# A change to a kernel

A Trainium2 kernel in raw Bass. Each change is traced through the code before it is run; then its result is given, and at the end why.

## The inputs

From the reference program:

~~~python
D_MODEL = 1024
BATCH = 1
SEQ = 256
DEPTH = 2
BRANCH_WIDTH = 512
N_BRANCHES = 3
SWA_Q_HEADS = 8
SWA_KV_HEADS = 2
SWA_GROUP = SWA_Q_HEADS // SWA_KV_HEADS
SWA_HEAD_DIM = BRANCH_WIDTH // SWA_Q_HEADS
WINDOW = 128
N_BUCKETS = 32
MAX_DISTANCE = 128
CONV_CHANNELS = BRANCH_WIDTH
CONV_WIDTH = 31
MLA_HEADS = 8
MLA_Q_RANK = 256
MLA_KV_RANK = 128
MLA_NOPE_DIM = 64
MLA_ROPE_DIM = 32
MLA_V_DIM = BRANCH_WIDTH // MLA_HEADS
ROPE_THETA = 10000.0
Q_BLOCK = 128
D_FF = 4 * D_MODEL
EPS = 1e-6
NEG_INF = -1e30
IN_SPLIT_SIZES = (
    SWA_Q_HEADS * SWA_HEAD_DIM,
    SWA_KV_HEADS * SWA_HEAD_DIM,
    SWA_KV_HEADS * SWA_HEAD_DIM,
    2 * CONV_CHANNELS,
    MLA_Q_RANK,
    MLA_KV_RANK,
    MLA_ROPE_DIM,
    N_BRANCHES * D_MODEL,
)
IN_COLS = sum(IN_SPLIT_SIZES)
IN_SPLIT_POINTS = tuple(sum(IN_SPLIT_SIZES[: i + 1]) for i in range(len(IN_SPLIT_SIZES) - 1))
DEPTH_2 = 1
GRID_W = 64
CTX_LEN = 256
H_RET = 4
RET_DK = 128
RET_DV = 128
RET_W = H_RET * RET_DV
def setup_inputs(seed=0):
    out = dict(first_inputs(seed))
    for name, value in second_inputs(seed + 1).items():
        if name != "x":
            out[name + "_2"] = value
    return out
def setup_inputs(seed=0):
    import zlib
    import numpy as np
    out = dict(_drawn_inputs(seed))
    spreads = {}
    factors = {'swa_sinks': 5.902,
     'g_q_norm': 4.025,
     'g_kv_norm': 3.303,
     'b_conv_ln': 3.579,
     'norm_mix_post_2': 4.203,
     'norm_ffn_post_2': 6.246,
     'gdn_a_log_2': 2.812,
     'ret_gn_w_2': 4.008,
     'gdn_norm_w_2': 4.677}
    for name, (base, spread) in spreads.items():
        noise = np.random.default_rng([zlib.crc32(name.encode()), seed]).standard_normal(out[name].shape)
        drawn = base * np.exp(spread * noise) if base else spread * noise
        out[name] = jnp.asarray(drawn.astype(out[name].dtype))
    for name, factor in factors.items():
        out[name] = (out[name] * factor).astype(out[name].dtype)
    return out
~~~

## The kernel

This version passes the check below. Parts that the changes do not touch are left out, as marked.

~~~python
from contextlib import ExitStack
import numpy as np
import concourse.bass as bass
import concourse.mybir as mybir
ALU = mybir.AluOpType
ACT = mybir.ActivationFunctionType
AX = mybir.AxisListType
F32 = mybir.dt.float32
I32 = mybir.dt.int32
F32R = mybir.dt.float32r
P = 128
D = 1024
T = 256
KT = D // P
# ... lines 15 to 17 left out
HEADS = 8
# ... lines 19 to 27 left out
RH = 4
C = 128
EXPERTS = 64
# ... lines 31 to 81 left out
CP = {}
# ... lines 83 to 92 left out
def tables():
# ... lines 94 to 125 left out
    inv = (np.float32(10000.0) ** (-np.arange(32, dtype=np.float32) / np.float32(32))).astype(np.float32)
# ... lines 127 to 140 left out
def build(nc, stream, experts, params_once, params_layer, consts, positions, ctx_t, x_t, small, wt_rows, out):
    with ExitStack() as ctx:
# ... lines 143 to 146 left out
        ps = ctx.enter_context(nc.psum_tensor("ps", [P, 8, 512], F32))
# ... lines 148 to 152 left out
        xT = sb("xT", [P, KT, T])
# ... lines 154 to 158 left out
        modT = sb("modT", [P, 48, 2])
        def carve(at_, *dims):
            n = int(np.prod(dims))
            v = arena[:, at_:at_ + n]
            if len(dims) == 1:
                return v
            names = "abc"[:len(dims)]
            return v.rearrange(f"p ({' '.join(names)}) -> p {' '.join(names)}", **dict(zip(names, dims)))
# ... lines 167 to 197 left out
        bias = sb("bias", [P, HEADS, 384])
# ... lines 199 to 219 left out
        def T_(name, n=None, start=0):
            return cst[:, CP[name] + start:CP[name] + start + n]
# ... lines 222 to 301 left out
        MOD_FIRST, MIX_FIRST = 4, 6
# ... lines 303 to 323 left out
        def copy_bias_tile(act, i):
            act.wait_ge(s_bf, i + 1)
            nc.scalar.copy(bias_tile(i), ps[:, 2 + i, :]).then_inc(s_bc, 1)
# ... lines 327 to 340 left out
        def load_bias(sp):
            sp.wait_ge(s_bs, 16 * 6 * QG)
            sp.dma_start(bias[:, :, :], bias_rows).then_inc(s_bl, 16)
        c2 = carve(0, CP_COLS - CP_FIRST)
        hT = carve(2820, KT, 2 * T)
# ... lines 346 to 352 left out
        gkT = carve(19244, RH, 2 * T)
        gqT = carve(21292, RH, T)
        gkt = carve(22316, 4, RH, C)
        gvt = carve(24364, 4, RH, C)
# ... lines 357 to 365 left out
        buf = [[carve(12036 + 3072 * d + 512 * n, RH, C) for n in range(6)] for d in range(2)]
        AT, MT, X, XT, U, PT = range(6)
        state = [carve(18180 + 512 * d, RH, C) for d in range(2)]
        r_prev = [[carve(12036 + 512 * (2 * d + s), RH, C) for s in range(2)] for d in range(2)]
        r_ks = [carve(14084, RH, C), hT[:, 4:8, 0:C]]
        r_qs = [carve(14596, RH, T), carve(15620, RH, T)]
        r_dm = carve(16644, RH, C)
# ... lines 373 to 379 stand in the diff
        mo = carve(16132, KT, T)
        oh = carve(18180, 2, RH, C)
        stat3 = carve(8964, 2 * T)
        h2T = carve(2820, KT, T)
# ... lines 384 to 415 left out
        part = [work[0:EXPERTS, 612 + n:613 + n] for n in range(4)]
# ... lines 417 to 428 left out
        def C2(name, n=C, start=0):
            o = CP[name] - CP_FIRST + start
            return c2[:, o:o + n]
        la = sm[:, 0:32].rearrange("p (t c) -> p t c", t=4)
        beta = sm[:, 32:64].rearrange("p (t c) -> p t c", t=4)
# ... lines 434 to 443 left out
        gpost = sm[:, 224:232]
        gffn = sm[:, 232:240]
# ... lines 446 to 449 left out
        be = [sm[:, 328 + 4 * d:332 + 4 * d] for d in range(2)]
        ksc = sm[:, 336:340]
        tmp_b = sm[:, 340:372].rearrange("p (t c) -> p t c", t=4)
        STEPS = [(q, s) for q in range(2) for s in range(2)]
        def tile_of(q, s, d):
            return 2 * q + (s if d == 0 else 1 - s)
        RET_STEPS = [(q, s, d) for q, s in STEPS[:3] for d in range(2)]
        F2 = ["fin", "cnorm", "m0", "xnorm"] + [f"m{i}" for i in range(1, MOD_FIRST)] + ["mt0"] + [f"rk{t}" for t in range(4)] + [f"rv{t}" for t in range(4)]
        F2 += [f"gk{h}" for h in range(4)] + [f"gv{h}" for h in range(4)] + ["gab"]
        F2 += ["rq2", "rq3", "gqA", "gqB", "m4", "m5"] + [f"l2k{h}" for h in range(4)] + ["m6", "m7", "l2qA", "l2qB", "mt1"]
        F2 += ["m8", "m9", "m10", "m11", "mt2", "rkv000", "rkv001", "krT2", "krT3", "rkv010", "rkv011", "qrT2", "qrT3", "rkv100", "rkv101"]
# ... lines 461 to 478 stand in the diff
        full2 = [sem(f"result_full_{b}") for b in range(8)]
        free2 = [sem(f"result_free_{b}") for b in range(8)]
        events = {name: sem(name) for name in (
            "squares", "modulated", "unit_squares", "heads_ready",
# ... lines 483 to 522 left out
        def E_(name):
            return events[name]
        def b2(name):
            return F2_AT[name] % 8
        def bank2(name, *dims):
            v = ps[:, b2(name), :]
            return v if not dims else v.rearrange("p (a b) -> p a b", a=dims[0])
        def room(pe, name):
            if F2_AT[name] >= 8:
                pe.wait_ge(free2[b2(name)], F2_AT[name] // 8)
        def got(eng, name):
            eng.wait_ge(full2[b2(name)], F2_AT[name] // 8 + 1)
        def read(eng, name):
            eng.sem_inc(free2[b2(name)], 1)
        def over(a, shape):
            return a.broadcast_to(shape)
        def heads_col(a, n=C):
            return a.rearrange("p (h o) -> p h o", o=1).broadcast_to([P, a.shape[1], n])
        def heads_row(a, h=RH):
            return a.rearrange("p (o n) -> p o n", o=1).broadcast_to([P, h, a.shape[1]])
        def second_tensor(pe):
# ... lines 544 to 546 left out
            def mul(o, lhs, rhs, start, stop, **kw):
                mm = nc.tensor.matmul(o, lhs, rhs, start=start, stop=stop, **kw)
                if pend and start and not stop:
                    mm.then_inc(used[pend.pop()], 1)
                return mm
            def take():
                c = chunk_at[0]
                chunk_at[0] += 1
                pe.wait_ge(landed[c % SLOTS], 16 * (c // SLOTS + 1))
                return slot_raw[c % SLOTS][:, :]
            def spent():
                assert not pend
                pend.append((chunk_at[0] - 1) % SLOTS)
            def done(mm, name):
                mm.then_inc(full2[b2(name)], 1)
            def stats(name, src, nk, n, o=0):
                room(pe, name)
                for k in range(nk):
                    mm = mul(bank2(name)[:, o:o + n], ones_m, src(k), k == 0, k == nk - 1)
                done(mm, name)
            pe.wait_ge(E_("squares"), 1)
# ... lines 568 to 585 left out
            pe.wait_ge(E_("squares"), 2)
# ... lines 587 to 589 left out
            pe.wait_ge(E_("squares"), 3)
# ... lines 591 to 594 left out
            pe.wait_ge(E_("modulated"), 1)
            for nm in ("rk", "rv"):
                w = take()
                for t in range(4):
                    room(pe, f"{nm}{t}")
                    if nm == "rk" and t == 2:
                        pe.wait_ge(E_("normed"), 2)
# ... lines 602 to 625 left out
            def features(names, w, rhs, nk, o=0):
                for i, name in enumerate(names):
                    room(pe, name)
                    for j in range(2):
                        for k in range(nk):
                            a = o + ((2 * i + j) * nk + k) * P
                            mm = mul(bank2(name, 2)[:, j, :], w[:, a:a + P], rhs(k), k == 0, k == nk - 1)
                    done(mm, name)
            xh = lambda k: hT[:, k, T:2 * T]
            features(["gqA", "gqB"], take(), xh, KT)
            spent()
            def unit_sums(names, src, first):
                for i, name in enumerate(names):
                    pe.wait_ge(E_("unit_squares"), first + i)
# ... lines 640 to 654 left out
                    mm = nc.tensor.transpose(bank2(name)[:, h * P:(h + 1) * P], src(h), T_("ident", P))
# ... lines 656 to 701 left out
            def heads4(name, lhs, rhs, more=None):
                room(pe, name)
                for h in range(4):
                    y = bank2(name)[:, h * P:(h + 1) * P]
                    mm = nc.tensor.matmul(y, lhs(h), rhs(h), start=True, stop=more is None)
# ... lines 707 to 725 stand in the diff
                        pe.wait_ge(E_("level_mask"), 2 * (7 * i + n) + d + 1)
# ... lines 727 to 732 stand in the diff
                        if n < 6:
                            heads4(f"XU{n}_{q}{s}{d}", lambda h: B[XT][:, h, :], lambda h: B[U][:, h, :])
                        heads4(f"UX{n}_{q}{s}{d}", lambda h: B[U][:, h, :], lambda h: B[XT][:, h, :])
                for d in range(2):
                    B = buf[d]
# ... lines 738 to 744 left out
                if q:
# ... lines 746 to 749 left out
                    for d in range(2):
# ... lines 751 to 753 left out
                        heads4(f"o{q}{s}{d}", lambda h: B[PT][:, h, :], lambda h: B[MT][:, h, :],
                               (lambda h: B[AT][:, h, :], lambda h: state[d][:, h, :]))
                for d in range(2):
                    B = buf[d]
# ... lines 758 to 788 stand in the diff
        def experts_tensor(pe):
            mm = nc.tensor.matmul
            ones_m = ones[:, :]
            GU, XG, Y, ACC = 0, 1, 2, 4
            def weights_in(n, k):
                return gu[n % IN_RING][:, :].rearrange("p (m k c) -> p k m c", m=4, k=KT)[:, k]
            def weights_out(n, k, half):
# ... lines 796 to 804 stand in the diff
            for t in range(2):
                for n in range(2):
                    for j in range(4):
                        z = nc.tensor.transpose(ps[:, ACC + 2 * t + n, j * P:(j + 1) * P], h2T[:, 4 * n + j, t * P:(t + 1) * P], T_("ident", P))
# ... lines 809 to 823 left out
            mm(ps[:, 3, 192:256], C2("strict_f"), sel[1], start=False, stop=True).then_inc(E_("tables_full"), 1)
            shared_in(1)
            pe.wait_ge(E_("routing"), 2)
            mm(ps[0:64, 2, 0:2], C2("strict_f")[0:64, 0:64], spare_n[0:64, :], start=True, stop=True).then_inc(E_("tables_full"), 1)
# ... lines 828 to 830 left out
                    z = nc.tensor.transpose(ps[:, t, k * P:(k + 1) * P], hid_shared[t][:, k * P:(k + 1) * P], T_("ident", P))
# ... lines 832 to 851 left out
            nc.tensor.transpose(ps[0:UNITS, 2, 0:P], table[:, 0, :], T_("ident", P)).then_inc(E_("tables_full"), 1)
# ... lines 853 to 890 left out
                    z = nc.tensor.transpose(ps[:, GU, k * P:(k + 1) * P], hid[:, k * P:(k + 1) * P], T_("ident", P))
# ... lines 892 to 936 left out
                    z = nc.tensor.transpose(ps[:, k // 2, (k % 2) * T + t * P:(k % 2) * T + (t + 1) * P], y_norm[:, t, k * P:(k + 1) * P], T_("ident", P))
# ... lines 938 to 941 left out
        def second_scalar(act):
# ... lines 943 to 948 left out
            A(sq2[:, :, 0:T], xT[:, :, :], ACT.Square).then_inc(E_("squares"), 1)
            def copy_mod(i):
# ... lines 951 to 953 left out
                nc.scalar.copy(mod_row(i), bank2(f"m{i}")).then_inc(E_("mod_rows"), 1)
                act.wait_ge(E_("mod_rows"), i + 1)
                read(act, f"m{i}")
            act.wait_ge(E_("mean_squares"), 1)
            A(stat2[:, 0:T], stat2[:, 0:T], ACT.Sqrt).then_inc(E_("roots"), 1)
            act.wait_ge(E_("loads2"), 48)
            A(sq2[:, :, T:2 * T], ctxT, ACT.Square).then_inc(E_("squares"), 1)
            act.wait_ge(E_("x_steps"), 1)
            A(sq2[:, :, 0:T], xT[:, :, :], ACT.Square).then_inc(E_("squares"), 1)
            act.wait_ge(E_("mean_squares"), 2)
            A(stat2[:, T:2 * T], stat2[:, T:2 * T], ACT.Sqrt).then_inc(E_("roots"), 1)
            copy_mod(0)
            act.wait_ge(E_("mean_squares"), 3)
            A(stat2[:, 0:T], stat2[:, 0:T], ACT.Sqrt).then_inc(E_("roots"), 1)
            for i in range(1, MOD_FIRST):
                copy_mod(i)
            act.wait_ge(E_("normed"), 1)
            for k in range(KT):
                z = A(hT[:, k, 0:T], hT[:, k, 0:T], ACT.Identity, bias=modT[:, k, 1:2], scale=gmix[:, 0, k:k + 1])
            z.then_inc(E_("modulated"), 1)
# ... lines 974 to 1008 left out
            for h in range(4):
                act.wait_ge(E_("convs"), h + 1)
                link(A(gkT[:, h, :], gkT[:, h, :], ACT.Silu))
                A(gkt[:, h, :, :].rearrange("p h d -> p (h d)"), gkT[:, h, :], ACT.Square).then_inc(E_("unit_squares"), 1)
# ... lines 1013 to 1018 left out
            for i in range(2):
                act.wait_ge(E_("convs"), 2 * i + 10)
                link(A(gqT[:, 2 * i:2 * i + 2, :], gqT[:, 2 * i:2 * i + 2, :], ACT.Silu))
                A(gvt[:, i, :, :].rearrange("p (a h) d -> p a (h d)", a=2), gqT[:, 2 * i:2 * i + 2, :], ACT.Square).then_inc(E_("unit_squares"), 1)
            copy_mod(6)
            copy_mod(7)
            for h in range(6):
                act.wait_ge(E_("mean_squares"), h + 4)
                A(l2[h], l2[h], ACT.Sqrt).then_inc(E_("roots"), 1)
# ... lines 1028 to 1061 left out
            for t in range(4):
                got(act, f"gvt{t}")
                link(nc.scalar.copy(gvt[:, t, :, :], bank2(f"gvt{t}", 4)))
                read(act, f"gvt{t}")
            act.sem_inc(E_("copied"), 1)
# ... lines 1067 to 1072 stand in the diff
                    B = buf[d]
                    act.wait_ge(E_("last"), 2 * i + d + 1)
                    A(eglast[d], glast[d], ACT.Exp)
                    link(A(etail[d], etail[d], ACT.Exp))
# ... lines 1077 to 1082 stand in the diff
                        link(nc.scalar.copy(buf[d][U], bank2(f"U{n}_{q}{s}{d}", 4)))
                        read(act, f"U{n}_{q}{s}{d}")
                        act.sem_inc(E_("u_copied"), 1)
# ... lines 1086 to 1090 left out
                for d in range(2):
                    got(act, f"v{q}{s}{d}")
                    link(nc.scalar.copy(buf[d][MT], bank2(f"v{q}{s}{d}", 4)))
                    read(act, f"v{q}{s}{d}")
                    act.sem_inc(E_("vnew"), 1)
                if q:
                    for d in range(2):
                        got(act, f"Gq{q}{s}{d}")
# ... lines 1099 to 1134 stand in the diff
            act.wait_ge(E_("tables_full"), 1)
            A(rw[:, 0, :, :], ps[:, 2, 0:P].rearrange("p (t e) -> p t e", t=2), ACT.Exp, scale=-1.0).then_inc(E_("router_exp"), 1)
            for i in range(4):
                act.wait_ge(E_("turned"), i + 1)
                nc.scalar.copy(h2_hi[i // 2][:, 512 * (i % 2):512 * (i % 2) + 512], ps[:, 4 + i, :]).then_inc(E_("h2_rounded"), 1)
            for t in range(2):
# ... lines 1141 to 1143 left out
                A(silu_g, ps[:, t, 0:256], ACT.Silu).then_inc(E_("silu_done"), 1)
            def copy_hidden(dst, bank, n):
                act.wait_ge(E_("hidden_turned"), n)
                nc.scalar.copy(dst, ps[:, bank, 0:256].rearrange("p (k s) -> p k s", k=2)).then_inc(E_("hidden_copied"), 1)
            for t in range(2):
                copy_hidden(hidT[:, t, :, :], t, t + 1)
            def copy_gathered(g, i):
                act.wait_ge(E_("gathered"), 4 * g + i + 1)
                nc.scalar.copy(xg[g % 2][:, 2 * i:2 * i + 2, :], ps[:, 1, :].rearrange("p (k s) -> p k s", k=2)).then_inc(E_("gathered_copied"), 1)
            for i in range(4):
                copy_gathered(0, i)
            for i in range(UNITS):
# ... lines 1156 to 1158 left out
                A(silu_g, ps[:, 0, 0:256], ACT.Silu).then_inc(E_("silu_done"), 1)
# ... lines 1160 to 1164 left out
                for half in range(2):
# ... lines 1166 to 1168 left out
                    nc.scalar.copy(y_hi[:, 512 * half:512 * half + 512], ps[:, 2 + half, :]).then_inc(E_("y_by_scalar"), 1)
# ... lines 1170 to 1174 left out
            z.then_inc(E_("squares"), 1)
            act.wait_ge(E_("mean_squares"), 14)
            A(y_scale, y_scale, ACT.Sqrt).then_inc(E_("roots"), 1)
            act.wait_ge(E_("roots"), 14)
            for half in range(2):
                A(y_norm[:, 0, 512 * half:512 * half + 512], ps[:, 4 + half, :], ACT.Identity, scale=y_scale[:, 0:1]).then_inc(E_("y_by_scalar"), 1)
# ... lines 1181 to 1183 left out
        def sync_tail(sp):
# ... lines 1185 to 1197 left out
            for half in range(2):
                sp.wait_ge(E_("x_out"), half + 1)
                sp.dma_start(out[:, 4 * half:4 * half + 4, :], xT[:, 4 * half:4 * half + 4, :]).then_inc(s_out, 16)
# ... lines 1201 to 1216 left out
        def second_vector(dve):
            link = Step(dve, E_("vector_step_2"))
            tt, ts, stt = nc.vector.tensor_tensor, nc.vector.tensor_scalar, nc.vector.scalar_tensor_tensor
            cp, red = nc.vector.tensor_copy, nc.vector.tensor_reduce
            def inv(a, src, n):
                link(ts(a, src, 1.0 / n, EPS, ALU.mult, ALU.add))
# ... lines 1223 to 1225 left out
            nc.vector.reciprocal(stat2[:, 0:T], stat2[:, 0:T]).then_inc(E_("mean_squares"), 1)
            dve.wait_ge(E_("roots"), 1)
# ... lines 1228 to 1230 left out
            dve.sem_inc(E_("x_steps"), 1)
# ... lines 1232 to 1242 left out
            for name, o, n in (("cnorm", T, 2), ("xnorm", 0, 3)):
# ... lines 1244 to 1247 left out
                nc.vector.reciprocal(st, st).then_inc(E_("mean_squares"), 1)
                dve.wait_ge(E_("roots"), n)
# ... lines 1250 to 1254 left out
            dve.sem_inc(E_("normed"), 1)
            for k in range(KT):
                z = ts(hT[:, k, T:2 * T], hT[:, k, T:2 * T], gmix[:, 1, k:k + 1], modT[:, k, 0:1], ALU.mult, ALU.add)
            z.then_inc(E_("normed"), 1)
# ... lines 1259 to 1305 left out
            def scale_keys(n):
# ... lines 1307 to 1310 left out
                tt(r_ks[n % 2], kr[:, tile_of(q, s, d), :, :], heads_col(kdec[:, 4 * d:4 * d + 4]), ALU.mult).then_inc(E_("ret_keys_scaled"), 1)
            units = [f"l2k{h}" for h in range(4)] + ["l2qA", "l2qB"]
            for h, name in enumerate(units):
# ... lines 1314 to 1316 left out
                nc.vector.reciprocal(l2[h], l2[h]).then_inc(E_("mean_squares"), 1)
# ... lines 1318 to 1320 left out
            for h in range(6):
                dve.wait_ge(E_("roots"), h + 4)
# ... lines 1323 to 1382 left out
                z = nc.vector.memset(state[d], 0.0)
            link(z)
            for i, (q, s) in enumerate(STEPS):
# ... lines 1386 to 1395 stand in the diff
                    e = slice(4 * d, 4 * d + 4)
                    g = f"{q}{s}{d}"
                    B = buf[d]
                    tri = heads_row(C2("tri_f" if d == 0 else "tri_b"))
                    got(dve, "Gr" + g)
                    Gr = bank2("Gr" + g, 4)
# ... lines 1402 to 1404 left out
                    link(tt(B[PT], Gr, heads_col(gcol[:, t, e]), ALU.subtract))
                    read(dve, "Gr" + g)
                    dve.sem_inc(E_("last"), 1)
                    link(tt(B[PT], B[PT], tri, ALU.mult))
                    dve.sem_inc(E_("relative"), 1)
# ... lines 1410 to 1434 stand in the diff
                        g = f"{n}_{q}{s}{d}"
                        if n == 0:
                            got(dve, "U" + g)
                            link(tt(B[X], heads_row(T_("ident", P)), bank2("U" + g, 4), ALU.subtract))
                            read(dve, "U" + g)
                            dve.sem_inc(E_("inverse"), 1)
                        if n < 6:
                            lev = "level_f" if d == 0 else "level_b"
# ... lines 1443 to 1451 stand in the diff
                            read(dve, "XU" + g)
# ... lines 1453 to 1467 stand in the diff
                    link(tt(buf[d][X], gkt[:, t, :, :], heads_col(etail[d]), ALU.mult))
                    dve.sem_inc(E_("tail"), 1)
# ... lines 1470 to 1496 left out
            for n, o in enumerate((o_ret, o_gdn)):
# ... lines 1498 to 1507 left out
                nc.vector.reciprocal(r8, r8).then_inc(E_("mean_squares"), 1)
                dve.wait_ge(E_("roots"), n + 10)
                link(tt(o3, o3, col(r8), ALU.mult))
                dve.sem_inc(E_("heads_normed"), 1)
            dve.wait_ge(E_("gates_ready_2"), 1)
            for nm, dst, g, z_ in (("ryT", ryT, "ret_gn", rgT), ("gyT", gyT, "gdn_norm", gzT)):
                for t in range(2):
# ... lines 1515 to 1518 left out
                    read(dve, f"{nm}{t}")
                dve.sem_inc(E_("branch_inputs"), 1)
            dve.wait_ge(E_("gates_ready_2"), 2)
# ... lines 1522 to 1557 stand in the diff
            link(nc.vector.reciprocal(sc, sc))
            rb = vec[:, VP["router_bias"]:VP["router_bias"] + 64].rearrange("p (o e) -> p o e", o=1).broadcast_to([P, 2, 64])
            link(tt(bi, sc, rb, ALU.add))
# ... lines 1561 to 1583 left out
            for i in range(4):
                dve.wait_ge(E_("h2_rounded"), i + 1)
                o = slice(512 * (i % 2), 512 * (i % 2) + 512)
                tt(h2_lo[i // 2][:, o], ps[:, 4 + i, :], h2_hi[i // 2][:, o].bitcast(F32), ALU.subtract).then_inc(E_("h2_rest"), 1)
# ... lines 1588 to 1620 left out
            def hidden(dst, src, bank, weight, n):
# ... lines 1622 to 1624 left out
                else:
                    stt(dst, src, weight, ps[:, bank, 256:512], ALU.mult, ALU.mult).then_inc(E_("expert_hidden_ready"), 1)
# ... lines 1627 to 1672 left out
            spread = lambda a, n: a.rearrange("p (j o) -> p j o", o=1).broadcast_to([P, 16, n])
# ... lines 1674 to 1684 left out
            cp(token_of[0:UNITS, :], ps[0:UNITS, 2, 0:P]).then_inc(E_("routing"), 1)
# ... lines 1686 to 1691 left out
            for i in range(UNITS):
# ... lines 1693 to 1697 left out
                    dve.wait_ge(E_("combined"), i - 1)
                ts(give[i % 2][:, :], token_row, table[:, 0, q:q + 1], None, ALU.is_equal).then_inc(E_("gives_ready"), 1)
                for half in range(2):
# ... lines 1701 to 1707 stand in the diff
            nc.vector.reciprocal(y_scale, y_scale).then_inc(E_("mean_squares"), 1)
            dve.wait_ge(E_("roots"), 14)
            for half in range(2):
# ... lines 1711 to 1718 left out
        def _(sp):
            sp.dma_start(xT[:, :, :], x_t).then_inc(s_x, 16)
# ... lines 1721 to 1736 left out
        def _(pe):
# ... lines 1738 to 1741 left out
            def mul(o, lhs, rhs, start, stop):
                mm = nc.tensor.matmul(o, lhs, rhs, start=start, stop=stop)
                if pending and start and not stop:
                    mm.then_inc(used[pending.pop()], 1)
                return mm
            def spent(chunk):
                assert not pending
                pending.append(chunk % SLOTS)
            pe.wait_ge(s_ones, 1)
            for l in range(LAYERS):
# ... lines 1752 to 1756 left out
                def done(mm, name, chunk=None):
                    mm.then_inc(full[bank_of(name)], 1)
# ... lines 1759 to 1843 left out
                        mm = nc.tensor.transpose(ps[:, T_BANK + n % 2, s * P:(s + 1) * P], probs[:, n % 3, s * P:(s + 1) * P], T_("ident", P))
# ... lines 1845 to 1966 left out
        def gate_conv(act, l):
            act.wait_ge(s_cv, at(l, 1, 1))
            act.wait_ge(s_cl, at(l, 2, 1))
            nc.scalar.activation(upad[:, :, 0:T], conv[:, :, :], ACT.Square).then_inc(s_cc, 1)
        def gate_conv_var(act, l):
            act.wait_ge(s_var, at(l, 4, 3))
            nc.scalar.activation(stat[:, 0, :], stat[:, 0, :], ACT.Sqrt).then_inc(s_std, 1)
# ... lines 1974 to 1978 left out
        def _(act):
            link = Step(act, a_chain)
            for l in range(LAYERS):
# ... lines 1982 to 1985 left out
                nc.scalar.activation(sq[:, :, :], xT[:, :, :], ACT.Square).then_inc(s_sq, 1)
                act.wait_ge(s_var, at(l, 4, 1))
                nc.scalar.activation(stat[:, 0, :], stat[:, 0, :], ACT.Sqrt).then_inc(s_std, 1)
                if l == 0:
                    act.wait_ge(s_load, 16 * 4)
                    nc.scalar.activation(csil[:, :, 0], vec[:, VP["c"]:VP["c"] + 8], ACT.Exp, scale=-1.0)
                    nc.scalar.activation(csil[:, :, 1], vec[:, VP["c_ctx"]:VP["c_ctx"] + 8], ACT.Exp, scale=-1.0).then_inc(s_sil, 1)
                for i in range(2):
                    wait_full(act, f"q{i}", l)
                    nc.scalar.copy(qT[:, 2 * i:2 * i + 2, :], pair(f"q{i}")).then_inc(free[bank_of(f"q{i}")], 1)
                wait_full(act, "kv", l)
                nc.scalar.copy(kv[:, :, :], pair("kv")).then_inc(free[bank_of("kv")], 1)
# ... lines 1998 to 2001 left out
                nc.scalar.activation(csq[:, 0:2, :], pair("cq"), ACT.Square).then_inc(s_cq, 1)
# ... lines 2003 to 2019 left out
                if l == 0:
                    act.wait_ge(s_ang, 1)
                    nc.scalar.activation(rope_cs[64:96, 0, :], turns[64:96, 0, :], ACT.Sin)
                    nc.scalar.activation(rope_cs[64:96, 1, :], turns[64:96, 1, :], ACT.Sin,
                                         scale=cst[64:96, CP["rope_sign"]:CP["rope_sign"] + 1]).then_inc(s_sin, 1)
# ... lines 2025 to 2048 left out
                def exps(n):
                    act.wait_ge(s_nm, at(l, 16, n + 1))
                    for t, (a, e) in enumerate(SEG):
                        mm = nc.scalar.activation(probs[:, n % 3, a:e], probs[:, n % 3, a:e], ACT.Exp,
                                                  bias=nmax[:, n % 3, t:t + 1], accum_out=esum[:, n % 3, t:t + 1])
# ... lines 2054 to 2108 left out
        def _(dve):
            link = Step(dve, v_chain)
            tt, ts, stt = nc.vector.tensor_tensor, nc.vector.tensor_scalar, nc.vector.scalar_tensor_tensor
# ... lines 2112 to 2172 left out
            for l in range(LAYERS):
# ... lines 2174 to 2247 left out
                def soften(n):
# ... lines 2249 to 2256 left out
                    scale = 64 ** -0.5 if n < 8 else 96 ** -0.5
# ... lines 2258 to 2362 left out
def _features(w, first, count, width=P):
# ... lines 2364 to 2380 left out
def _mix_stream(w_in, w_ret, w_gdn, w_o):
    r = np.arange
    S = 2064
# ... lines 2384 to 2446 left out
    got = r.results[0]["out_0"]
    return np.ascontiguousarray(got.transpose(2, 1, 0).reshape(1, T, D))
~~~

## The check

Each version is built for the chip and then run in the instruction-level simulator with its race detector on. The run must end, and the outputs must be finite and agree with the reference within bounds. A version can fail by a data race, a semaphore race, a deadlock, NaN or inf, wrong values, a read of memory that it has not written, or a refusal by the build. The simulator fills memory that was never written with NaN and refuses most reads of bytes that still belong to an earlier tile.

## Change 1, to the kernel above

~~~diff
--- before.py
+++ after.py
@@ -373,7 +373,15 @@
         r_tmp = hT[:, 0:4, 0:C]
         rgT = carve(6916, 4, T)
         gzT = carve(7940, 4, T)
-        gates2 = carve(22316, 16, T)
+        gates_early = carve(9988, 4, T)
+        gates_late = carve(22316, 12, T)
+        sq_post = carve(22316, KT, T)
+        def gates2(a, n):
+            return gates_early[:, a:a + n, :] if a < 4 else gates_late[:, a - 4:a - 4 + n, :]
+        EARLY = [("rg", n) for n in range(4)] + [("gz", n) for n in range(4)] + [("ga", n) for n in range(4)]
+        def early_home(n):
+            nm, k = EARLY[n]
+            return {"rg": rgT, "gz": gzT, "ga": gates_early}[nm][:, k, :]
         ryT = carve(12036, 4, T)
         gyT = carve(13060, 4, T)
         merged2 = carve(14084, KT, T)
@@ -461,18 +469,24 @@
         F2 += [f"gkt{t}" for t in range(4)] + [f"gvt{t}" for t in range(4)] + ["gcol", "oret2", "oret3"]
         for q, s in STEPS:
             for d in range(2):
-                g = f"{q}{s}{d}"
-                F2 += ["Gr" + g, "Br" + g, "KK" + g] + (["KQ" + g] if q else [])
+                F2 += [f"Gr{q}{s}{d}"]
+            for d in range(2):
+                F2 += [f"KK{q}{s}{d}", f"Br{q}{s}{d}"]
+            if q:
+                F2 += [f"KQ{q}{s}{d}" for d in range(2)]
+            i = STEPS.index((q, s))
+            F2 += [f"early{3 * i}"]
             for n in range(7):
                 F2 += [f"U{n}_{q}{s}{d}" for d in range(2)]
+                if n == 0:
+                    F2 += [f"early{3 * i + 1}"]
                 for d in range(2):
                     F2 += ([f"XU{n}_{q}{s}{d}"] if 0 < n < 6 else []) + ([f"UX{n}_{q}{s}{d}"] if n else [])
             F2 += [f"w{q}{s}{d}" for d in range(2)] + [f"v{q}{s}{d}" for d in range(2)]
             if q:
                 F2 += [f"Gq{q}{s}{d}" for d in range(2)] + [f"o{q}{s}{d}" for d in range(2)]
-            F2 += [f"S{q}{s}{d}" for d in range(2)]
-        F2 += [f"rg{i}" for i in range(2)] + [f"gz{i}" for i in range(2)] + [f"ga{i}" for i in range(8)]
-        F2 += ["ryT0", "ryT1", "gyT0", "gyT1"]
+            F2 += [f"S{q}{s}{d}" for d in range(2)] + [f"early{3 * i + 2}"]
+        F2 += [f"ga{i}" for i in range(2, 6)] + ["ryT0", "ryT1", "gyT0", "gyT1", "ga6", "ga7"]
         F2 += [f"wr{i}" for i in range(4)] + [f"wg{i}" for i in range(4)] + [f"wo{i}" for i in range(4)] + ["mnorm", "fnorm"]
         F2_AT = {name: n for n, name in enumerate(F2)}
         assert len(F2_AT) == len(F2)
@@ -707,19 +721,35 @@
                     if more is not None:
                         mm = nc.tensor.matmul(y, more[0](h), more[1](h), start=False, stop=True)
                 done(mm, name)
+            xh = lambda k: hT[:, k, T:2 * T]
+            early_chunk = [None]
+            def early(n):
+                if n % 4 == 0:
+                    early_chunk[0] = take()
+                name = f"early{n}"
+                room(pe, name)
+                for k in range(KT):
+                    a = ((n % 4) * KT + k) * P
+                    mm = mul(bank2(name)[:, 0:T], early_chunk[0][:, a:a + P], xh(k), k == 0, k == KT - 1)
+                done(mm, name)
+                if n % 4 == 3:
+                    spent()
             for i, (q, s) in enumerate(STEPS):
+                def keys(d):
+                    t = tile_of(q, s, d)
+                    return lambda h: gkT[:, h, t * P:(t + 1) * P]
                 for d in range(2):
-                    t = tile_of(q, s, d)
-                    g = f"{q}{s}{d}"
-                    B = buf[d]
-                    pe.wait_ge(E_("spread"), 4 * i + 2 * d + 1)
-                    heads4("Gr" + g, lambda h: B[U][:, h, :], lambda h: C2("tri_f" if d == 0 else "tri_b"))
-                    pe.wait_ge(E_("spread"), 4 * i + 2 * d + 2)
-                    heads4("Br" + g, lambda h: B[X][:, h, :], lambda h: T_("ident", P))
-                    kt = lambda h: gkT[:, h, t * P:(t + 1) * P]
-                    heads4("KK" + g, kt, kt)
-                    if q:
-                        heads4("KQ" + g, kt, lambda h: gqT[:, h, (t - 2) * P:(t - 1) * P])
+                    pe.wait_ge(E_("spread"), 4 * i + d + 1)
+                    heads4(f"Gr{q}{s}{d}", lambda h: buf[d][U][:, h, :], lambda h: C2("tri_f" if d == 0 else "tri_b"))
+                for d in range(2):
+                    heads4(f"KK{q}{s}{d}", keys(d), keys(d))
+                    pe.wait_ge(E_("spread"), 4 * i + d + 3)
+                    heads4(f"Br{q}{s}{d}", lambda h: buf[d][X][:, h, :], lambda h: T_("ident", P))
+                if q:
+                    for d in range(2):
+                        t = tile_of(q, s, d)
+                        heads4(f"KQ{q}{s}{d}", keys(d), lambda h: gqT[:, h, (t - 2) * P:(t - 1) * P])
+                early(3 * i)
                 for n in range(7):
                     for d in range(2):
                         B = buf[d]
@@ -727,6 +757,8 @@
                         if n:
                             pe.wait_ge(E_("inverse"), 2 * (6 * i + n - 1) + d + 1)
                         heads4(f"U{n}_{q}{s}{d}", lambda h: B[MT][:, h, :], lambda h: B[X][:, h, :] if n else T_("ident", P))
+                    if n == 0:
+                        early(3 * i + 1)
                     for d in range(2) if n else ():
                         B = buf[d]
                         pe.wait_ge(E_("u_copied"), 2 * (6 * i + n - 1) + d + 1)
@@ -758,31 +790,35 @@
                     pe.wait_ge(E_("vnew"), 2 * i + d + 1)
                     pe.wait_ge(E_("tail"), 2 * i + d + 1)
                     heads4(f"S{q}{s}{d}", lambda h: B[X][:, h, :], lambda h: B[MT][:, h, :])
-            features(["rg0", "rg1"], take(), xh, KT)
-            spent()
-            features(["gz0", "gz1"], take(), xh, KT)
-            spent()
-            for i in range(4):
+                early(3 * i + 2)
+            for i in range(1, 3):
                 features([f"ga{2 * i}", f"ga{2 * i + 1}"], take(), xh, KT)
                 spent()
             for nm, src in (("ryT", o_ret), ("gyT", o_gdn)):
                 pe.wait_ge(E_("heads_normed"), 1 if nm == "ryT" else 2)
                 for t in range(2):
                     turned(f"{nm}{t}", lambda h: src[:, t, h, :])
+            features(["ga6", "ga7"], take(), xh, KT)
+            spent()
             pe.wait_ge(E_("branch_inputs"), 1)
             features([f"wr{i}" for i in range(4)], take(), lambda k: ryT[:, k, :], 4)
             spent()
             pe.wait_ge(E_("branch_inputs"), 2)
             features([f"wg{i}" for i in range(4)], take(), lambda k: gyT[:, k, :], 4)
             spent()
-            pe.wait_ge(E_("merged2"), 1)
+            def merged_part(k):
+                pe.wait_ge(E_("merged2"), k // 2 + 1)
+                return merged2[:, k, :]
+            def squares_part(first):
+                def part(k):
+                    pe.wait_ge(E_("squares"), first + k // 2)
+                    return sq_post[:, k, :]
+                return part
             for i in range(2):
-                features([f"wo{2 * i}", f"wo{2 * i + 1}"], take(), lambda k: merged2[:, k, :], KT)
+                features([f"wo{2 * i}", f"wo{2 * i + 1}"], take(), merged_part, KT)
                 spent()
-            pe.wait_ge(E_("squares"), 4)
-            stats("mnorm", lambda k: gates2[:, k, :], KT, T)
-            pe.wait_ge(E_("squares"), 5)
-            stats("fnorm", lambda k: gates2[:, k, :], KT, T)
+            stats("mnorm", squares_part(4), KT, T)
+            stats("fnorm", squares_part(8), KT, T)
             for b in range(8):
                 pe.wait_ge(free2[b], (len(F2) - b + 7) // 8)
             experts_tensor(pe)
@@ -796,9 +832,9 @@
                 return dn[n % OUT_RING][:, :].rearrange("p (m k c) -> p k m c", m=8, k=2)[:, k, 4 * half:4 * half + 4]
             def wide(b, rows=slice(0, P)):
                 return ps[rows, b, :].rearrange("p (m c) -> p m c", m=4)
-            pe.wait_ge(E_("modulated"), 2)
             for t in range(2):
                 for k in range(KT):
+                    pe.wait_ge(E_("modulated"), 2 + k // 2)
                     z = mm(ps[:, 2, 64 * t:64 * t + 64], h2T[:, k, t * P:(t + 1) * P],
                            w_small[:, 128 + 64 * k:192 + 64 * k], start=(k == 0), stop=(k == KT - 1))
             z.then_inc(E_("tables_full"), 1)
@@ -1067,6 +1103,10 @@
             act.wait_ge(E_("decay_ready"), 3)
             link(A(egcol, gcol, ACT.Exp))
             act.sem_inc(E_("decay_exps"), 1)
+            def copy_early(n):
+                got(act, f"early{n}")
+                link(nc.scalar.copy(early_home(n), bank2(f"early{n}")[:, 0:T]))
+                read(act, f"early{n}")
             for i, (q, s) in enumerate(STEPS):
                 for d in range(2):
                     g = f"{q}{s}{d}"
@@ -1077,6 +1117,8 @@
                     act.wait_ge(E_("relative"), 2 * i + d + 1)
                     link(A(B[PT], B[PT], ACT.Exp))
                     act.sem_inc(E_("decays"), 1)
+                copy_early(3 * i)
+                copy_early(3 * i + 1)
                 for n in range(1, 7):
                     for d in range(2):
                         got(act, f"U{n}_{q}{s}{d}")
@@ -1099,36 +1141,38 @@
                         link(A(buf[d][AT], bank2(f"Gq{q}{s}{d}", 4), ACT.Exp))
                         read(act, f"Gq{q}{s}{d}")
                         act.sem_inc(E_("gq_exp"), 1)
-            for i in range(2):
-                got(act, f"rg{i}")
-                link(A(rgT[:, 2 * i:2 * i + 2, :], bank2(f"rg{i}", 2), ACT.Silu))
-                read(act, f"rg{i}")
-            for i in range(2):
-                got(act, f"gz{i}")
-                link(A(gzT[:, 2 * i:2 * i + 2, :], bank2(f"gz{i}", 2), ACT.Silu))
-                read(act, f"gz{i}")
-            act.sem_inc(E_("gates_ready_2"), 1)
-            for i in range(8):
+                copy_early(3 * i + 2)
+            link(A(gates_early, gates_early, ACT.Tanh, scale=0.5))
+            for i in range(2, 4):
                 got(act, f"ga{i}")
-                link(A(gates2[:, 2 * i:2 * i + 2, :], bank2(f"ga{i}", 2), ACT.Tanh, scale=0.5))
+                link(A(gates2(2 * i, 2), bank2(f"ga{i}", 2), ACT.Tanh, scale=0.5))
                 read(act, f"ga{i}")
-            act.sem_inc(E_("gates_ready_2"), 1)
             for n in range(2):
                 act.wait_ge(E_("mean_squares"), n + 10)
                 A(r8, r8, ACT.Sqrt).then_inc(E_("roots"), 1)
-            act.wait_ge(E_("x_steps"), 2)
-            A(gates2[:, 0:8, :], mo, ACT.Square).then_inc(E_("squares"), 1)
+            link(A(rgT, rgT, ACT.Silu))
+            link(A(gzT, gzT, ACT.Silu))
+            act.sem_inc(E_("gates_ready_2"), 1)
+            for i in range(4, 8):
+                got(act, f"ga{i}")
+                link(A(gates2(2 * i, 2), bank2(f"ga{i}", 2), ACT.Tanh, scale=0.5))
+                read(act, f"ga{i}")
+            act.sem_inc(E_("gates_ready_2"), 1)
+            for i in range(4):
+                got(act, f"wo{i}")
+                A(sq_post[:, 2 * i:2 * i + 2, :], bank2(f"wo{i}", 2), ACT.Square, scale=0.5).then_inc(E_("squares"), 1)
             act.wait_ge(E_("mean_squares"), 12)
             A(stat3[:, 0:T], stat3[:, 0:T], ACT.Sqrt).then_inc(E_("roots"), 1)
-            act.wait_ge(E_("x_steps"), 3)
-            A(gates2[:, 0:8, :], xT[:, :, :], ACT.Square).then_inc(E_("squares"), 1)
+            for i in range(4):
+                act.wait_ge(E_("x_steps"), i + 2)
+                A(sq_post[:, 2 * i:2 * i + 2, :], xT[:, 2 * i:2 * i + 2, :], ACT.Square).then_inc(E_("squares"), 1)
             act.wait_ge(E_("mean_squares"), 13)
-            A(stat3[:, 0:T], stat3[:, 0:T], ACT.Sqrt).then_inc(E_("roots"), 1)
-            act.wait_ge(E_("normed"), 3)
-            for k in range(KT):
-                z = A(h2T[:, k, :], h2T[:, k, :], ACT.Identity, bias=modT[:, 24 + k, 0:1], scale=gffn[:, k:k + 1])
-            link(z)
-            act.sem_inc(E_("modulated"), 1)
+            A(stat3[:, T:2 * T], stat3[:, T:2 * T], ACT.Sqrt).then_inc(E_("roots"), 1)
+            for i in range(4):
+                act.wait_ge(E_("normed"), i + 3)
+                for k in (2 * i, 2 * i + 1):
+                    z = A(h2T[:, k, :], h2T[:, k, :], ACT.Identity, bias=modT[:, 24 + k, 0:1], scale=gffn[:, k:k + 1])
+                z.then_inc(E_("modulated"), 1)
             experts_scalar(act, link)
         def experts_scalar(act, link):
             A = nc.scalar.activation
@@ -1386,10 +1430,11 @@
                 for d in range(2):
                     t = tile_of(q, s, d)
                     e = slice(4 * d, 4 * d + 4)
-                    link(cp(buf[d][U], heads_col(la[:, t, e])))
-                    dve.sem_inc(E_("spread"), 1)
-                    link(cp(buf[d][X], heads_col(beta[:, t, e])))
-                    dve.sem_inc(E_("spread"), 1)
+                    cp(buf[d][U], heads_col(la[:, t, e])).then_inc(E_("spread"), 1)
+                for d in range(2):
+                    t = tile_of(q, s, d)
+                    e = slice(4 * d, 4 * d + 4)
+                    cp(buf[d][X], heads_col(beta[:, t, e])).then_inc(E_("spread"), 1)
                     tt(be[d], beta[:, t, e], egcol[:, t, e], ALU.mult)
                 for d in range(2):
                     t = tile_of(q, s, d)
@@ -1410,25 +1455,21 @@
                 for d in range(2):
                     g = f"{q}{s}{d}"
                     B = buf[d]
-                    tri = heads_row(C2("tri_f" if d == 0 else "tri_b"))
                     strict = heads_row(C2("strict_f" if d == 0 else "strict_b"))
-                    dve.wait_ge(E_("decays"), 2 * i + d + 1)
-                    link(tt(B[PT], B[PT], tri, ALU.mult))
-                    link(tt(B[AT], B[PT], strict, ALU.mult))
                     got(dve, "KK" + g)
-                    link(tt(B[AT], B[AT], bank2("KK" + g, 4), ALU.mult))
+                    link(tt(B[AT], bank2("KK" + g, 4), strict, ALU.mult))
                     read(dve, "KK" + g)
                     got(dve, "Br" + g)
                     link(tt(B[AT], B[AT], bank2("Br" + g, 4), ALU.mult))
                     read(dve, "Br" + g)
+                    dve.wait_ge(E_("decays"), 2 * i + d + 1)
+                    link(tt(B[AT], B[AT], B[PT], ALU.mult))
                     lev = "level_f" if d == 0 else "level_b"
                     link(tt(B[MT], B[AT], heads_row(C2(lev)), ALU.mult))
                     dve.sem_inc(E_("level_mask"), 1)
-                    link(tt(B[XT], heads_row(T_("ident", P)), B[MT], ALU.subtract))
-                    if q:
-                        got(dve, "KQ" + g)
-                        link(tt(B[PT], B[PT], bank2("KQ" + g, 4), ALU.mult))
-                        read(dve, "KQ" + g)
+                for d in range(2):
+                    B = buf[d]
+                    tt(B[XT], heads_row(T_("ident", P)), B[MT], ALU.subtract)
                 for n in range(7):
                     for d in range(2):
                         B = buf[d]
@@ -1443,9 +1484,21 @@
                             got(dve, "U" + g)
                             link(tt(B[MT], B[AT], heads_row(C2(lev, C, C * (n + 1))), ALU.mult))
                             dve.sem_inc(E_("level_mask"), 1)
+                    if q and n == 0:
+                        for d in range(2):
+                            B = buf[d]
+                            link(tt(B[PT], B[PT], heads_row(C2("tri_f" if d == 0 else "tri_b")), ALU.mult))
+                            got(dve, f"KQ{q}{s}{d}")
+                            link(tt(B[PT], B[PT], bank2(f"KQ{q}{s}{d}", 4), ALU.mult))
+                            read(dve, f"KQ{q}{s}{d}")
                     for d in range(2) if n else ():
                         B = buf[d]
                         g = f"{n}_{q}{s}{d}"
+                        if n == 6:
+                            t = tile_of(q, s, d)
+                            tt(B[AT], gvt[:, t, :, :], heads_col(beta[:, t, 4 * d:4 * d + 4]), ALU.mult)
+                            got(dve, "U" + g)
+                            tt(B[X], gkt[:, t, :, :], heads_col(be[d]), ALU.mult)
                         if n < 6:
                             got(dve, "XU" + g)
                             link(tt(B[X], B[X], bank2("XU" + g, 4), ALU.subtract))
@@ -1453,15 +1506,7 @@
                         got(dve, "UX" + g)
                         link(tt(B[XT], B[XT], bank2("UX" + g, 4), ALU.subtract))
                         read(dve, "UX" + g)
-                        if n < 6:
-                            dve.sem_inc(E_("inverse"), 1)
-                for d in range(2):
-                    t = tile_of(q, s, d)
-                    e = slice(4 * d, 4 * d + 4)
-                    B = buf[d]
-                    tt(B[AT], gvt[:, t, :, :], heads_col(beta[:, t, e]), ALU.mult)
-                    link(tt(B[X], gkt[:, t, :, :], heads_col(be[d]), ALU.mult))
-                    dve.sem_inc(E_("rhs"), 1)
+                        dve.sem_inc(E_("inverse" if n < 6 else "rhs"), 1)
                 for d in range(2):
                     t = tile_of(q, s, d)
                     got(dve, f"w{q}{s}{d}")
@@ -1522,36 +1567,37 @@
             for n, nm in enumerate(("wr", "wg")):
                 for i in range(4):
                     name = f"{nm}{i}"
-                    g = gates2[:, 8 * n + 2 * i:8 * n + 2 * i + 2, :]
+                    g = gates2(8 * n + 2 * i, 2)
                     m = merged2[:, 2 * i:2 * i + 2, :]
                     got(dve, name)
                     link(stt(m if n == 0 else g, g, 1.0, bank2(name, 2), ALU.add, ALU.mult))
                     read(dve, name)
                     if n:
-                        link(tt(m, m, g, ALU.add))
-            dve.sem_inc(E_("merged2"), 1)
+                        tt(m, m, g, ALU.add).then_inc(E_("merged2"), 1)
             for i in range(4):
                 got(dve, f"wo{i}")
-                link(ts(mo[:, 2 * i:2 * i + 2, :], bank2(f"wo{i}", 2), 0.5, None, ALU.mult))
+                dve.wait_ge(E_("squares"), i + 4)
+                for k in range(2):
+                    z = ts(mo[:, 2 * i + k, :], bank2(f"wo{i}", 2)[:, k, :], 0.5, gpost[:, 2 * i + k:2 * i + k + 1], ALU.mult, ALU.mult)
+                link(z)
                 read(dve, f"wo{i}")
-            dve.sem_inc(E_("x_steps"), 1)
             got(dve, "mnorm")
             inv(stat3[:, 0:T], bank2("mnorm")[:, 0:T], D)
             read(dve, "mnorm")
             nc.vector.reciprocal(stat3[:, 0:T], stat3[:, 0:T]).then_inc(E_("mean_squares"), 1)
             dve.wait_ge(E_("roots"), 12)
-            link(tt(mo, mo, heads_row(stat3[:, 0:T], KT), ALU.mult))
-            for k in range(KT):
-                z = stt(xT[:, k, :], mo[:, k, :], gpost[:, k:k + 1], xT[:, k, :], ALU.mult, ALU.add)
-            link(z)
-            dve.sem_inc(E_("x_steps"), 1)
+            for i in range(4):
+                pair2 = slice(2 * i, 2 * i + 2)
+                link(tt(mo[:, pair2, :], mo[:, pair2, :], heads_row(stat3[:, 0:T], 2), ALU.mult))
+                tt(xT[:, pair2, :], xT[:, pair2, :], mo[:, pair2, :], ALU.add).then_inc(E_("x_steps"), 1)
             got(dve, "fnorm")
-            inv(stat3[:, 0:T], bank2("fnorm")[:, 0:T], D)
+            inv(stat3[:, T:2 * T], bank2("fnorm")[:, 0:T], D)
             read(dve, "fnorm")
-            nc.vector.reciprocal(stat3[:, 0:T], stat3[:, 0:T]).then_inc(E_("mean_squares"), 1)
+            nc.vector.reciprocal(stat3[:, T:2 * T], stat3[:, T:2 * T]).then_inc(E_("mean_squares"), 1)
             dve.wait_ge(E_("roots"), 13)
-            link(tt(h2T, xT[:, :, :], heads_row(stat3[:, 0:T], KT), ALU.mult))
-            dve.sem_inc(E_("normed"), 1)
+            for i in range(4):
+                pair2 = slice(2 * i, 2 * i + 2)
+                tt(h2T[:, pair2, :], xT[:, pair2, :], heads_row(stat3[:, T:2 * T], 2), ALU.mult).then_inc(E_("normed"), 1)
             dve.wait_ge(E_("router_exp"), 1)
             sc, bi, wt = rw[:, 0, :, :], rw[:, 1, :, :], rw[:, 2, :, :]
             link(ts(sc, sc, 1.0, None, ALU.add))
@@ -1701,7 +1747,7 @@
                     dve.wait_ge(E_("y_by_scalar"), 2 * i + half + 1)
                     o = slice(512 * half, 512 * half + 512)
                     tt(y_lo[:, o], ps[:, 2 + half, :], y_hi[:, o].bitcast(F32), ALU.subtract).then_inc(E_("y_by_vector"), 1)
-            dve.wait_ge(E_("squares"), 6)
+            dve.wait_ge(E_("squares"), 12)
             sums = y_sum.rearrange("p (t n) -> p t n", t=2)
             link(tt(y_scale, sums[:, :, 0], sums[:, :, 1], ALU.add))
             link(ts(y_scale, y_scale, 1.0 / D, EPS, ALU.mult, ALU.add))
~~~

### Trace

1. Inventory, in diff order.
- Arena: `gates2` becomes `gates_early` (9988..11012) and `gates_late` (22316..25388). `sq_post` is 22316..24364. `early_home` maps 12 early tiles to rgT, gzT and gates_early.
- F2: order inside a step changes, `early0..11` join, rg/gz/ga0/ga1 leave, and ga6/ga7 move behind gyT1.
- PE step: Gr pair, KK/Br pairs, KQ pair, `early` three times per step.
- PE tail: ga2..ga5, turns, ga6/7, per-pair waits on merged2 and squares.
- Router: `modulated` waits 2..5.
- Scalar: `copy_early`, later Silu, squares from the wo banks, pairwise x squares and modulation.
- Vector: spread order, AT built without tri, XT unlinked, KQ later, rhs operands built at n = 6, pairwise tail, `squares` 12.

2. Does F2 order equal PE order? With q=1, offsets are Gr0 0, Gr1 1, KK0 2, Br0 3, KK1 4, Br1 5, KQ0 6, KQ1 7, early 8, U0 9 and 10, early 11, U1 12 and 13, XU/UX 14..17. The PE code issues in that order, and q=0 drops 6 and 7 in both. Step end is S0, S1, `early{3i+2}`. The tail is ga2..5, ryT, gyT, ga6, ga7, wr, wg, wo in both.

3. Can `room` close a cycle inside a step? Offset 8 needs Gr0 freed, 9 Gr1, 10 KK0, 11 Br0, 12 KK1, 13 Br1. Vector frees KK and Br before it needs anything later than Br1 from PE; its wait on `decays` is met by scalar before `copy_early(3 * i)`. Offset 14 needs KQ0, freed under `if q and n == 0`, after U0 only, and U0 is offset 9. No cycle. For q=0, early{3i+2} stands eight after UX6 of d=0, already read by vector; the next Gr0 needs UX6 of d=1. S is followed by vector's step end before the next spread. Scalar's `copy_early(3*i+1)` needs Br0 freed, which precedes any need of U1 copies.

4. Tail cycle? With early11 at x: ga2..ga5 are x+1..x+4, ryT x+5, x+6, gyT x+7, x+8, ga6 x+9, ga7 x+10. Scalar frees ga2 and ga3, then serves `mean_squares` 10 and 11. Vector needs those roots for heads_normed, and PE needs heads_normed for ryT; PE reaches ryT without ga4 being freed, since ryT0 needs x-3. gyT1 needs early11, read earlier. ga6 needs ga2. Scalar issues `gates_ready_2` 1 before waiting for ga4, so vector can read ryT/gyT; wr0 (x+11) needs ga4, read by scalar then. The second gates_ready follows ga7, which PE issues before any branch_inputs wait. Free of cycles.

5. Weight chunks. `early` takes at n = 0, 4, 8 and calls `spent()` at 3, 7, 11. `a = ((n % 4) * KT + k) * P` tiles 32 blocks of 128, as `features` does over two names. Take order stays rg, gz, ga0/1, ga2/3, ga4/5, ga6/7, wr. Between spent and the next start only `heads4` intervenes, which calls `nc.tensor.matmul`, so early(4)'s first `mul` pops pend and the assertion holds.

6. Spread counts. U writes increment 1, 2 and X writes 3, 4 per step; PE waits `4*i+d+1` and `4*i+d+3`. The Trainium skill's PSUM page states that VectorE is strict FIFO, and the increment is attached to each producing copy. Overwriting U and X is safe in later steps because UX6 and S of the previous step were consumed.

7. AT algebra. PT outside tri is exp(0)=1 after the masked multiply, so KK·strict·Br·PT is zero outside strict, finite, and equal inside. Each tt has at most one PSUM input, as the skill's PSUM page requires. For q=1, tri and KQ multiply PT later, still before rhs and therefore before o.

8. XT is unlinked: can PE read it early? PE's first XT read is XU1, after U1 waited `inverse`. That inc follows `link(tt(B[X], ...))`, a later vector op than both XT writes, on a FIFO queue. MT's overwrite also stands after that link. The same holds for vector's own XT subtraction.

9. n = 6. AT's last reader is vector at n = 5. X is read by PE's U6; `got(dve, "U" + g)` stands before the X write. UX6 reads U and XT only. be[d] was written long before, with many links since. `rhs` rises after the linked XT subtraction, twice per step, behind AT and X on the queue.

10. Early bytes. rgT, gzT and gates_early are now written during the steps. Lines 346-352 and 357-365, which place kr, o_ret, o_gdn and others, are left out, so a live tenant at 6916..8964 or 9988..11012 cannot be excluded. Printed tenants avoid them: hT ends at 6916, buf starts at 12036, stat3 is 8964..9476. Any retention reads up to `oret3` are earlier on the PE and vector queues than early0's full signal and `relative`.

11. gates_late over gkt/gvt: ga2's write follows copy_early(11), whose matmul follows S, which waited `tail`, after vector's last gkt read. gvt's last printed read precedes rhs. sq_post over gates 4..11: the first write follows wo0, which waited merged2 = 4, after every gate read. gates2(2, 2) stays in early and gates2(4, 2) starts late at 0.

12. Counters. squares: 3 before, wo 4..7, x 8..11, experts 12; stats start at 4 and 8, vector waits 12. x_steps: 1, then 2..5, waited as `i + 2`. normed: 2 before, then 3..6. modulated: 1, then 2..5, waited as `2 + k // 2`. merged2: 4. All agree.

13. wo banks have two readers: scalar squares, then vector waits `squares` i+4, so the PSUM bank is not shared at once; only vector frees it. Square with scale 0.5 equals the old squared mo. gpost moves ahead of stat3, which commutes. The x squares rewrite sq_post only after vector had mnorm. ts with an immediate and a [P,1] pointer is a legal pair of scalars. stat3's second half is inside its 2*T carve.

14. Forecast: no printed line yields a race, cycle, count error or wrong value. The riskiest new access is the early write into rgT/gzT/gates_early during the recurrence, ordered by early's full signal but with tenants partly unprinted. The riskiest visible one, the X rewrite at n = 6, is closed by `got(dve, "U" + g)`. The version is expected to pass.

Verdict before the run: it passes the check (chance of passing: 83 in 100).

### Result

The version passed the check. It also gave the right result on a Trainium2 chip.

## Why change 1 passed

A near version failed with a data race:

~~~text
PsumBankConflict: PSUM bank conflict (core 0): Activation READ(ps) and the earlier DVE READ(ps) both use PSUM bank 4, partitions 0-31, and nothing orders them: the earlier instruction is DVE instruction #1370 and engine Activation is only synchronized with DVE instructions through #1368.
[cut]
~~~

From that version to this one:

~~~diff
--- before.py
+++ after.py
@@ -1577,8 +1577,8 @@
             for i in range(4):
                 got(dve, f"wo{i}")
+                dve.wait_ge(E_("squares"), i + 4)
                 for k in range(2):
                     z = ts(mo[:, 2 * i + k, :], bank2(f"wo{i}", 2)[:, k, :], 0.5, gpost[:, 2 * i + k:2 * i + k + 1], ALU.mult, ALU.mult)
                 link(z)
-                dve.wait_ge(E_("squares"), i + 4)
                 read(dve, f"wo{i}")
             got(dve, "mnorm")
~~~

The easiest place to break is the post-norm tail. Two engines now read each `wo{i}` bank. Scalar squares it straight from PSUM with `A(sq_post[:, 2 * i:2 * i + 2, :], bank2(f"wo{i}", 2), ACT.Square, scale=0.5).then_inc(E_("squares"), 1)`, and vector scales it into `mo`. Both start from `got` on the same `wo{i}`, so the full signal does not order them against each other.

The deciding rule is in the Trainium skill's PSUM page: two different engines on one bank and quadrant at once collide, reads against reads included. The message applies the same rule.

The line that keeps it right is `dve.wait_ge(E_("squares"), i + 4)`, placed before the two `ts` reads. With 3 increments earlier, square i brings the count to i + 4, so vector reads only after scalar has finished.

In the near version that wait stood after `link(z)`. It still delayed `read`, the freeing of the bank, but not the reads. Its message shows an unordered Activation read and DVE read of `ps` in bank 4. The message names neither instruction, but the printed `F2` lists put `wo0` at index 300, and 300 % 8 is bank 4; the moved wait changes the order of the `wo` reads alone, so the pair is the `wo0` Square and a `ts` of the same bank. With the wait moved up, the simulator run passed and the chip gave the right result.

The trace in hindsight. Step 13 decided it: "vector waits `squares` i+4, so the PSUM bank is not shared at once". Step 12 supplied its count of 3 earlier increments. Step 14 named other accesses as riskier.

Step 3 is false for the q=0 steps: "`copy_early(3*i+1)` needs Br0 freed". There early{3i+1} stands at offset 9 and needs offset 1, Gr1; Br0 holds only for q=1. No cycle follows either way.

Step 10 rested on left-out arena lines, and step 8 on an unprinted `link`. The pass settles for the simulator that no live tenant was hit at 6916..8964 or 9988..11012. The chip's right result is separate evidence.

To carry over. When a change lets a second engine read a matmul's PSUM bank, check that a wait orders the two engines' reads themselves; a wait placed only before the bank is freed does not stop a read-read collision.
